# A change to a kernel

A Trainium2 kernel in raw Bass. Each change is traced through the code before it is run; then its result is given, and at the end why.

## The inputs

From the reference program:

~~~python
D_MODEL = 1024
BATCH = 1
SEQ = 256
DEPTH = 2
GRID_W = 64
CTX_LEN = 256
CHUNK = 128
NORM_EPS = 1e-6
ROPE_BASE = 10000.0
NEG_INF = -1e30
RET_HEADS = 4
RET_DK = 128
RET_DV = 256
RET_QK_W = RET_HEADS * RET_DK
RET_V_W = RET_HEADS * RET_DV
SSM_HEADS = 16
SSM_HEAD_DIM = 64
SSM_GROUPS = 2
SSM_STATE = 128
SSM_CONV = 3
SSM_INNER = SSM_HEADS * SSM_HEAD_DIM
SSM_BC_W = SSM_GROUPS * SSM_STATE
SSM_XBC_W = SSM_INNER + 2 * SSM_BC_W
ATT_HEADS = 8
ATT_KV_HEADS = 2
ATT_HEAD_DIM = 128
ATT_WINDOW = 128
ATT_BLOCK = 128
ATT_Q_W = ATT_HEADS * ATT_HEAD_DIM
ATT_KV_W = ATT_KV_HEADS * ATT_HEAD_DIM
N_BRANCH = 3
BRANCH_W = RET_V_W
D_FF = 2816
N_EXPERTS = 8
TOP_K = 2
MOE_BLOCK = 128
N_DENSE = (DEPTH + 1) // 2
N_MOE = DEPTH // 2
IN_SPLITS = (RET_QK_W, RET_QK_W, RET_V_W, RET_V_W, SSM_INNER, SSM_XBC_W, SSM_HEADS, ATT_Q_W, ATT_KV_W, ATT_KV_W, N_BRANCH * D_MODEL)
IN_W = sum(IN_SPLITS)
kernel_name = 'hybrid_ret_ssd_swa_moe_dit'
~~~

The reference program's inputs, by name, type and shape:

~~~text
x: float32 [1, 256, 1024]
c: float32 [1, 1024]
ctx: float32 [1, 256, 1024]
c_ctx: float32 [1024]
ada_w: float32 [2, 1024, 6144]
ada_b: float32 [2, 6144]
mix_norm_pre: float32 [2, 1024]
mix_norm_post: float32 [2, 1024]
ffn_norm_pre: float32 [2, 1024]
ffn_norm_post: float32 [2, 1024]
w_in: float32 [2, 1024, 10256]
ret_decay: float32 [2, 2, 4]
ssm_conv_w: float32 [2, 3, 1536]
ssm_conv_b: float32 [2, 1536]
ssm_dt_bias: float32 [2, 2, 16]
ssm_a_log: float32 [2, 2, 16]
ssm_d: float32 [2, 2, 16]
ssm_norm_w: float32 [2, 1024]
att_sink: float32 [2, 8]
w_branch: float32 [2, 3, 1024, 1024]
w_out: float32 [2, 1024, 1024]
ffn_w1: float32 [1, 1024, 2816]
ffn_w3: float32 [1, 1024, 2816]
ffn_w2: float32 [1, 2816, 1024]
moe_router: float32 [1, 1024, 8]
moe_w1: float32 [1, 8, 1024, 2816]
moe_w3: float32 [1, 8, 1024, 2816]
moe_w2: float32 [1, 8, 2816, 1024]
~~~

## The kernel

This version passes the check below. Parts that the changes do not touch are left out, as marked.

~~~python
from contextlib import ExitStack
import numpy as np
import concourse.bass as bass
from concourse import mybir
F32 = mybir.dt.float32
F32R = mybir.dt.float32r
ACT = mybir.ActivationFunctionType
ALU = mybir.AluOpType
AX = mybir.AxisListType
P = 128
D = 1024
KD = D // P
SEQ, CTX = 256, 256
NT = (SEQ + CTX) // P
TOK = NT * P
X_TILES, ALL_TILES = [2, 3], [0, 1, 2, 3]
DEPTH = 2
EPS = 1e-6
GRID_W = 64
BLK = 512
RH, DK, DV = 4, 128, 256
# ... lines 22 to 92 left out
def program(nc, t, dump=lambda *a: None):
    ctx = ExitStack()
    with ctx:
        top = [nc.sbuf_base + (-nc.sbuf_base) % 64]
        placed = {}
        def at(name, shape, dt, offset):
            if name not in placed:
                placed[name] = nc.alloc_sbuf_tensor_at(name, shape, dt, offset=offset)
            return placed[name]
# ... lines 102 to 120 left out
        xres = sb("xres", [P, NT, D])
        small = sb("small", [P, 128])
# ... lines 123 to 126 left out
        hT_at = top[0]
# ... lines 128 to 132 left out
        work = top[0]
        limit = nc.sbuf_usable_end - 64
        raw_loaded = [sem("raw_loaded0"), sem("raw_loaded1")]
        hi_ready, lo_ready, unit_used = sem("hi_ready"), sem("lo_ready"), sem("unit_used")
        x_in = [sem("ctx_in"), sem("x_in")]
        params_in = sem("params_in")
        dve_step, act_step, pool_step = Steps(sem("dve_step")), Steps(sem("act_step")), Steps(sem("pool_step"))
# ... lines 140 to 215 left out
        def project(pe, g, banks, tiles, src=None):
            for u in range(2):
                project_half(pe, g, u, banks, tiles, src)
        def project_half(pe, g, u, banks, tiles, src=None):
# ... lines 220 to 226 left out
            last.then_inc(unit_used, 1)
# ... lines 228 to 230 left out
        def stage_sem(name):
            guard = nc.semaphore(f"{name}_{stage_no[0]}")
            in_use.append((guard, guard.__enter__()))
            return in_use[-1][1]
# ... lines 235 to 266 left out
        def param_rows(eng, l, done):
            rows, nrows = row_bufs(l)
            for name, src in (("ada_b", t["ada_b"][l]), ("mix_pre", t["mix_norm_pre"][l]), ("ffn_pre", t["ffn_norm_pre"][l]),
                              ("conv_w", t["ssm_conv_w"][l].rearrange("w n -> (w n)")), ("conv_b", t["ssm_conv_b"][l])):
                eng.dma_start(rows[ROW[name]:ROW[name] + ROWS[name], :], src.rearrange("(a p) -> a p", p=P)).then_inc(done, 16)
# ... lines 272 to 276 left out
        def turn_params(pe, l, turned):
            rows, nrows = row_bufs(l)
# ... lines 279 to 284 left out
        def setup():
# ... lines 286 to 288 left out
            const_in, cond_in, row_in = (stage_sem(n) for n in ("const_in", "cond_in", "row_in"))
            turned, cond_turned, cond_out, summed, rows_out, ada_done = (
                stage_sem(n) for n in ("turned", "cond_turned", "cond_out", "summed", "rows_out", "ada_done"))
            unit_in = [stage_sem(f"ada_unit_in{i}") for i in range(8)]
            with nc.Block() as block:
                @block.sync
                def _(sp):
# ... lines 296 to 298 left out
                    for j, src in enumerate((t["ctx"], t["x"])):
                        sp.dma_start(xres[:, 2 * j:2 * j + 2, :], src[0].rearrange("(t p) d -> p t d", p=P)).then_inc(x_in[j], 16)
# ... lines 301 to 311 left out
                def _(act):
# ... lines 313 to 317 left out
                    for i in range(8):
                        act.wait_ge(summed, i + 1)
                        act.activation(row_buf[:, i % 2, :], ps[6 + i % 2][0:2, 0:256], ACT.Copy).then_inc(rows_out, 1)
                @block.tensor
                def _(pe):
# ... lines 323 to 326 left out
                    for i in range(9):
# ... lines 328 to 330 left out
                        if i:
                            n = i - 1
                            pe.wait_ge(rows_out, n + 1)
# ... lines 334 to 344 left out
        def other_params():
            turned = stage_sem("turned")
# ... lines 347 to 367 left out
            return cols[l][:, a:a + (n or ROWS[name])]
        def norm(l, tiles, which):
            A, B = gains[l][:, which, :, :], mods[l][:, 24 * which:24 * which + 8, :]
            n = len(tiles)
            xn = at("normed", [P, NT, D], F32, work)
# ... lines 373 to 386 stand in the diff
                        act.wait_ge(turned, d + 1)
                        if d >= 2:
                            act.wait_ge(parts, d - 1)
                        segs = [(0, 2 * P, 1), (2 * P, TOK, 0)] if n == NT else [(0, 2 * P, 0)]
                        for s, (a, b, c) in enumerate(segs):
                            ins = act.activation(tmp[:, d % 2, a:b], ps[d][:, a:b], ACT.Identity,
                                                 scale=A[:, d, c:c + 1], bias=B[:, d, c:c + 1])
                        ins.then_inc(affine, 1)
# ... lines 395 to 401 stand in the diff
                    dve_step(dve, dve.reciprocal(rstd[:, :], rstd[:, :]))
                    for tile in tiles:
                        dve.tensor_scalar(xn[:, tile, :], xres[:, tile, :], rstd[:, tile:tile + 1], None,
                                          ALU.mult).then_inc(normed, 1)
                    for d in range(KD):
# ... lines 407 to 409 left out
                        dve.tensor_tensor(hT[1][:, d, lo * P:hi * P], tmp[:, d % 2, 0:w],
                                          hT[0][:, d, lo * P:hi * P].bitcast(F32), ALU.subtract).then_inc(parts, 1)
                @block.tensor
                def _(pe):
                    pe.wait_ge(normed, n)
                    for d in range(KD):
                        for j, tile in enumerate(tiles):
                            last = pe.transpose(ps[d][:, j * P:(j + 1) * P], xn[:, tile, d * P:(d + 1) * P], ident)
                        last.then_inc(turned, 1)
            end_stage()
        def ssm_project(l):
# ... lines 421 to 429 left out
            (acc_set, conv_done, u_ready, turned, turned_out, dt_copied, dt_turned, dt_act,
             dt_dve, cum_sum, cum_out, exps_done) = (stage_sem(s) for s in names)
# ... lines 432 to 436 left out
            with nc.Block() as block:
# ... lines 438 to 444 left out
                def _(act):
                    split_hi(act, a1 + 1)
                    for n in range(3):
# ... lines 448 to 454 left out
                        act.wait_ge(unit_used, a1 + 2 * n + 2)
# ... lines 456 to 471 left out
                def _(dve):
                    def conv(n):
                        for i in range(4 * n, 4 * n + 4):
# ... lines 475 to 480 left out
                            dve.scalar_tensor_tensor(o[:, :, :-1], s[:, :, 1:], cw[:, 24 + i:25 + i], o[:, :, :-1],
                                                     ALU.mult, ALU.add).then_inc(conv_done, 1)
# ... lines 483 to 486 left out
                    dve.wait_ge(unit_used, a0 + 1)
# ... lines 488 to 495 left out
                    dve.tensor_scalar(tmp1[:, :], dta[:, :], 1.0, None, ALU.add).then_inc(dt_dve, 1)
# ... lines 497 to 520 left out
                def _(pe):
# ... lines 522 to 533 left out
                    last.then_inc(unit_used, 1)
                    for n in range(3):
# ... lines 536 to 539 left out
                        for u in range(2):
# ... lines 541 to 549 left out
                            last.then_inc(unit_used, 1)
# ... lines 551 to 585 left out
        def ssm_mix(l, tiles, ada_chunks):
# ... lines 587 to 626 left out
            with nc.Block() as block:
# ... lines 628 to 651 left out
                def _(dve):
# ... lines 653 to 675 left out
                    def add_intra(n):
# ... lines 677 to 680 left out
                        dve.tensor_tensor(yo, yo, ps[5 + 2 * (n % 2)][:, :], ALU.add).then_inc(intra_out, 1)
# ... lines 682 to 690 left out
                    for s, d, g in steps:
# ... lines 692 to 697 left out
                        if (s, d, g) in inters:
# ... lines 699 to 703 left out
                            dve.tensor_tensor(yo, yo, pt, ALU.add).then_inc(inter_out, 1)
                            n_in += 1
                        if s < NT - 1:
# ... lines 707 to 710 left out
                            if s:
                                dve.tensor_tensor(st, st, ps[n_up % 2][:, :], ALU.add).then_inc(update_out, 1)
# ... lines 713 to 778 left out
        def turn_to_outT(pe, src, tiles, f_range, ready, turned, parts, banks=range(8)):
            nb = len(banks)
            for f in f_range:
                if ready is not None:
                    pe.wait_ge(*ready(f))
                if f >= nb:
                    pe.wait_ge(parts, f - nb + 1)
# ... lines 786 to 788 left out
        def outT_hi(act, tiles, f, turned, hi_out, scale=1.0, banks=range(8)):
            lo, n = tiles[0] * P, len(tiles) * P
            act.wait_ge(turned, f + 1)
            act.activation(outT[0][:, f, lo:lo + n], ps[banks[f % len(banks)]][:, 0:n], ACT.Identity if not isinstance(scale, float) else ACT.Copy,
                           scale=scale).then_inc(hi_out, 1)
        def outT_lo(dve, tiles, f, hi_out, parts, scale=1.0, banks=range(8)):
            lo, n = tiles[0] * P, len(tiles) * P
            dve.wait_ge(hi_out, f + 1)
            dve.scalar_tensor_tensor(outT[1][:, f, lo:lo + n], ps[banks[f % len(banks)]][:, 0:n], scale,
                                     outT[0][:, f, lo:lo + n].bitcast(F32), ALU.mult, ALU.subtract).then_inc(parts, 1)
        LATE_BANKS = [4, 5, 6, 7]
        def ssm_gate(l, tiles):
# ... lines 801 to 803 left out
            junk = at("squares_junk", [P, 512], F32, work + 24576)
            gated, silu_out, squared, roots, scaled, turned, hi_out, parts = (
                stage_sem(s) for s in ("gated", "silu_out", "squared", "roots", "scaled", "turned", "hi_out", "parts"))
            ssq = small[:, 8:16]
            n = len(tiles)
            lo = 2 * tiles[0]
            with nc.Block() as block:
# ... lines 811 to 817 left out
                def _(act):
                    for g in range(SG):
                        for u in range(2):
                            split_hi(act, a0 + 2 * g + u + 2)
                        act.wait_ge(unit_used, a0 + 2 * g + 2)
                        if g:
                            act.wait_ge(gated, n)
                        for j in range(n):
                            act.activation(gate[:, j, :], ps[4 * g + j][:, :], ACT.Silu).then_inc(silu_out, 1)
                        for j, tile in enumerate(tiles):
# ... lines 828 to 834 stand in the diff
                        split_hi(act, a0 + 2 * SG + u + 2)
                    for f in range(KD):
                        outT_hi(act, tiles, f, turned, hi_out, norm_cols[l][:, 16 + f:17 + f], LATE_BANKS)
                @block.vector
                def _(dve):
                    for g in range(SG):
                        for j, tile in enumerate(tiles):
# ... lines 842 to 844 left out
                    dve.wait_ge(squared, 1)
                    dve.tensor_scalar(ssq[:, lo:8], ssq[:, lo:8], 1.0 / 512, EPS, ALU.mult, ALU.add).then_inc(roots, 1)
                    dve.wait_ge(roots, 2)
                    dve_step(dve, dve.reciprocal(ssq[:, lo:8], ssq[:, lo:8]))
                    for g in range(SG):
                        for tile in tiles:
                            yo = y[:, tile, g * 512:(g + 1) * 512]
                            ins = dve.tensor_scalar(yo, yo, ssq[:, 2 * tile + g:2 * tile + g + 1], None, ALU.mult)
                        ins.then_inc(scaled, 1)
                    for f in range(KD):
                        outT_lo(dve, tiles, f, hi_out, parts, norm_cols[l][:, 16 + f:17 + f], LATE_BANKS)
                @block.tensor
                def _(pe):
# ... lines 858 to 862 left out
                    turn_to_outT(pe, y, tiles, range(KD), lambda f: (scaled, f // 4 + 1), turned, parts, LATE_BANKS)
            end_stage()
        def merge(l, branch, tiles, first):
# ... lines 866 to 868 left out
            gate_out, merged_out = stage_sem("gate_out"), stage_sem("merged_out")
# ... lines 870 to 872 left out
            with nc.Block() as block:
# ... lines 874 to 880 left out
                def _(act):
                    for b in range(2):
# ... lines 883 to 885 left out
                        act.wait_ge(unit_used, a0 + 4 * b + 2)
# ... lines 887 to 891 left out
                def _(dve):
                    for b in range(2):
                        dve.wait_ge(unit_used, a0 + 4 * b + 4)
                        for j, tile in enumerate(tiles):
# ... lines 896 to 899 left out
                            else:
                                pt = part[:, j % 2, :]
                                dve_step(dve, dve.tensor_tensor(pt, gate[:, b, j, :], ps[4 + j][:, :], ALU.mult))
                                dve.tensor_tensor(out, out, pt, ALU.add).then_inc(merged_out, 1)
# ... lines 904 to 914 left out
        def rope(dve, out, src, tile, table, n_heads, tmp, axial):
            half = 32 if axial else 64
            pairs = n_heads * (2 if axial else 1)
            def parts(a):
# ... lines 919 to 967 left out
        def decays_dve(dve, l, lg_dve, lg_act, exps_done, decay_done):
# ... lines 969 to 972 left out
            dve.tensor_scalar(t2, t2, 1.0, None, ALU.add).then_inc(lg_dve, 1)
# ... lines 974 to 979 left out
            dve.tensor_tensor(decay[:, :, :], tmp[:, 0:4, :], tmp[:, 4:8, :], ALU.add).then_inc(decay_done, 1)
            dve.wait_ge(decay_done, 1)
        def ret_project(l, q_tiles):
# ... lines 983 to 985 left out
            out, turned, turned_out = stage_sem("out"), stage_sem("turned"), stage_sem("turned_out")
            lg_dve, lg_act, exps_done, decay_done = (stage_sem(n) for n in ("lg_dve", "lg_act", "exps_done", "decay_done"))
# ... lines 988 to 990 left out
            with nc.Block() as block:
# ... lines 992 to 998 left out
                def _(act):
                    decays_act(act, lg_dve, lg_act, exps_done)
                    for n in range(4):
                        for u in range(2):
                            split_hi(act, a0 + 2 * n + u + 2)
                        if n >= 2:
                            act.wait_ge(unit_used, a0 + 2 * n + 2)
# ... lines 1006 to 1145 left out
        def ret_gate(l, tiles):
# ... lines 1147 to 1149 left out
            junk = at("ret_junk", [P, DV], F32, work + 8192)
            squared, roots, silu_out, gated, turned, hi_out, parts = (
                stage_sem(s) for s in ("squared", "roots", "silu_out", "gated", "turned", "hi_out", "parts"))
            ssq = small[:, 0:16]
            n, lo = len(tiles), 4 * tiles[0]
            with nc.Block() as block:
# ... lines 1156 to 1162 left out
                def _(act):
                    for tile in tiles:
                        for h in range(RH):
                            ins = act.activation(junk[:, :], o[:, tile, h * DV:(h + 1) * DV], ACT.Square,
                                                 accum_out=ssq[:, 4 * tile + h:4 * tile + h + 1])
# ... lines 1168 to 1215 left out
        def att_project(l, q_tiles):
# ... lines 1217 to 1225 left out
            with nc.Block() as block:
# ... lines 1227 to 1233 left out
                def _(act):
                    for n in range(3):
                        for u in range(2):
                            split_hi(act, a0 + 2 * n + u + 2)
                        for i in range(turns[n], turns[n + 1]):
# ... lines 1239 to 1242 left out
                            act.activation(dst[:, lo:TOK], ps[bank0[n] + m][:, 0:TOK - lo], ACT.Copy).then_inc(turned_out, 1)
                @block.vector
                def _(dve):
                    for n in range(3):
                        w = heads_of[n] * AD
                        dve.wait_ge(unit_used, a0 + 2 * n + 2)
# ... lines 1249 to 1279 left out
        def att_mix(l, tiles):
# ... lines 1281 to 1283 left out
            scores, maxed, exp_done, summed, normed, turned, turned_out, summed_v, hi_out, parts = (
                stage_sem(s) for s in ("scores", "maxed", "exp_done", "summed", "normed", "turned", "turned_out", "summed_v", "hi_out", "parts"))
# ... lines 1286 to 1292 left out
            with nc.Block() as block:
                @block.scalar
                def _(act):
                    def exponentials(n):
                        w = keys(jobs[n][0]) * P
                        act.wait_ge(maxed, n + 1)
                        for h in range(AG):
                            act.activation(pr[:, n % 2, h, 0:w], ps[h][:, 0:w], ACT.Exp, bias=sc(0, n)[:, h:h + 1],
                                           accum_out=sc(2, n)[:, h:h + 1]).then_inc(exp_done, 1)
# ... lines 1302 to 1304 left out
                    for n, (tile, kv) in enumerate(jobs):
                        for k in range(keys(tile)):
                            act.wait_ge(turned, n_turn + 1)
                            act.activation(pT[:, k, :], ps[4 + k % 2][:, :], ACT.Copy).then_inc(turned_out, 1)
# ... lines 1309 to 1312 left out
                        act.activation(outT[0][:, 4 * kv:4 * kv + 4, tile * P:(tile + 1) * P],
                                       ps[6 + n % 2][:, :].rearrange("p (h t) -> p h t", h=AG), ACT.Copy).then_inc(hi_out, 1)
                @block.vector
                def _(dve):
# ... lines 1317 to 1342 left out
                    def tail(n):
                        tile, kv = jobs[n]
                        dve.wait_ge(hi_out, n + 1)
                        s = slice(tile * P, (tile + 1) * P)
                        dve.tensor_tensor(outT[1][:, 4 * kv:4 * kv + 4, s], ps[6 + n % 2][:, :].rearrange("p (h t) -> p h t", h=AG),
                                          outT[0][:, 4 * kv:4 * kv + 4, s].bitcast(F32), ALU.subtract).then_inc(parts, 1)
# ... lines 1349 to 1359 left out
                def _(pe):
# ... lines 1361 to 1371 left out
                    for n, (tile, kv) in enumerate(jobs):
# ... lines 1373 to 1383 left out
                        if n >= 2:
                            pe.wait_ge(parts, n - 1)
# ... lines 1386 to 1391 left out
        def post_rows_pe(pe, l, which, conds, rows_sum, rows_out, banks):
            for i, c in enumerate(conds):
                for half in range(2):
                    m = 2 * i + half
                    if m >= len(banks):
                        pe.wait_ge(rows_out, m - len(banks) + 1)
                    for d in range(4):
                        w = gains[l][:, 2 + which, 4 * half + d, c:c + 1].to_broadcast([P, P])
                        last = pe.matmul(ps[banks[m % len(banks)]][:, d * P:(d + 1) * P], w, ident, start=True, stop=True)
                    last.then_inc(rows_sum, 1)
        def post_rows_act(act, rows, conds, rows_sum, rows_out, banks):
            for i, c in enumerate(conds):
                for half in range(2):
                    m = 2 * i + half
# ... lines 1406 to 1441 stand in the diff
                    loads(sp, f"out{l}")
                @block.gpsimd
                def _(pool):
                    splits_lo(pool, f"out{l}")
                @block.scalar
                def _(act):
                    post_rows_act(act, rows, conds, rows_sum, rows_out, [0, 1, 2, 3])
                    for f in range(KD):
# ... lines 1450 to 1466 stand in the diff
                    pe.wait_ge(rows_out, 2 * len(conds))
                    turn_to_outT(pe, merged, tiles, range(KD), None, turned, parts)
                    pe.wait_ge(parts, KD)
                    for b in range(2):
                        project(pe, a0 + 2 * b, [4 * b + j for j in range(n)], tiles, outT)
            end_stage()
        def ffn_tensors():
            gT = [at(f"ffn_gT_{n}", [P, FT, TOK], F32R, outT_at + i * FT * TOK * 4) for i, n in enumerate(("hi", "lo"))]
            return gT, outT_at + 2 * FT * TOK * 4
        def ffn_up():
# ... lines 1477 to 1481 left out
            silu_out, g_done, chain = stage_sem("silu_out"), stage_sem("g_done"), stage_sem("chain")
# ... lines 1483 to 1485 left out
            with nc.Block() as block:
                @block.sync
                def _(sp):
                    with sp.Fori(0, rounds - 2) as i:
                        for u, w in enumerate((w1, w3)):
# ... lines 1491 to 1502 left out
                def _(act):
                    act.sem_inc(silu_out, 2)
                    with act.Fori(0, rounds) as i:
                        for u in range(2):
                            g = a0 + 2 + u
                            act.wait_ge(raw_loaded[g % 2], 16 * (g // 2 + 1) + 16 * i)
                            act.wait_ge(unit_used, 2 * i + g - 1)
                            act.activation(flat(whi, g), flat(raw, g), ACT.Copy).then_inc(hi_ready, 1)
# ... lines 1511 to 1515 left out
                def _(dve):
                    dve.sem_inc(g_done, 2)
                    with dve.Fori(0, rounds) as i:
                        dve.wait_ge(unit_used, 2 * i + a0 + 2)
# ... lines 1520 to 1528 left out
                def _(pe):
                    with pe.Fori(0, rounds) as i:
                        for u in range(2):
# ... lines 1532 to 1538 left out
                                    last = three(pe, ps[2 * u + j][:, :], a, [h[:, k, :] for h in hT], k == 0, k == KD - 1)
                            last.then_inc(unit_used, 1)
            end_stage()
        def ffn_down(l):
            a0, b0 = span["ffn_down"]
# ... lines 1544 to 1553 stand in the diff
                    loads(sp, "ffn_down")
                @block.gpsimd
                def _(pool):
                    splits_lo(pool, "ffn_down")
                @block.scalar
                def _(act):
# ... lines 1560 to 1573 stand in the diff
                    pe.wait_ge(rows_out, 4)
                    for g in range(a0, b0):
                        pe.wait_ge(lo_ready, g + 1)
                        wh, wl = view(whi, g), view(wlo, g)
                        for k in range(2):
                            kk = 2 * (g - a0) + k
                            for tile in ALL_TILES:
# ... lines 1581 to 1585 left out
                        last.then_inc(unit_used, 1)
            end_stage()
        R0 = ring_at
        RAW_RING, RING, AHEAD = 6, 3, 2
        moe_raw = at("moe_raw", [P, RAW_RING, 2048], F32, R0)
        moe_hi = at("moe_unit_hi", [P, RING, 2048], F32R, R0 + RAW_RING * 8192)
        moe_lo = at("moe_unit_lo", [P, RING, 2048], F32R, R0 + (RAW_RING + RING) * 8192)
        M0 = R0 + (RAW_RING + 2 * RING) * 8192
        htok = [at(f"moe_h_{n}", [P, 2, D], F32R, M0 + 8192 * i) for i, n in enumerate(("hi", "lo"))]
# ... lines 1595 to 1605 left out
        plan += [(w2, 2 * j, 2, 0, D) for j in range(FT // 2)]
# ... lines 1607 to 1617 left out
        def moe_route(l):
            rows = at("moe_rows", [P, 2, D], F32, work)
            xn = at("moe_xn", [P, 2, D], F32, work + 8192)
            wr = at("router", [P, KD, NE], F32, work + 16384)
            wr2 = [at(f"router_{n}", [P, KD, NE], F32R, work + 16640 + 256 * i) for i, n in enumerate(("hi", "lo"))]
# ... lines 1623 to 1633 stand in the diff
            gain, shift = gains[l][:, 1, :, 0:1], mods[l][:, 24:32, 0:1]
            with nc.Block() as block:
                @block.sync
                def _(sp):
                    sp.dma_start(wr[:, :, :], t["moe_router"][0].rearrange("(k p) n -> p k n", p=P)).then_inc(router_in, 16)
                    for v in range(RAW_RING):
                        load_moe(sp, 0, 0, v)
# ... lines 1641 to 1648 stand in the diff
                        act.wait_ge(rows_sum, m + 1)
                        act.activation(rows[:, m // 2, (m % 2) * 512:(m % 2 + 1) * 512], ps[m][:, :], ACT.Copy).then_inc(rows_out, 1)
                    for f in range(KD):
                        act.wait_ge(turned, f + 1)
                        act.activation(hT[0][:, f, 2 * P:TOK], ps[f][:, 0:2 * P], ACT.Copy).then_inc(hi_out, 1)
                    act.wait_ge(logits_out, 2)
                    for j in range(2):
                        ins = act.activation(ex[:, j, :], lg[:, j, :], ACT.Exp, bias=negm[:, j:j + 1])
                    ins.then_inc(exps, 1)
                @block.vector
                def _(dve):
# ... lines 1660 to 1666 stand in the diff
                    dve.wait_ge(rows_out, 4)
                    for j in range(2):
                        h = xn[:, j, :]
                        dve_step(dve, dve.scalar_tensor_tensor(h, xres[:, 2 + j, :], ssq[:, j:j + 1], rows[:, 0, :], ALU.mult, ALU.mult))
                        dve.tensor_tensor(h, h, rows[:, 1, :], ALU.add).then_inc(h_done, 1)
                        dve.wait_ge(h_done, j + 1)
                        dve_step(dve, dve.tensor_copy(htok[0][:, j, :], h))
                        dve_step(dve, dve.tensor_tensor(htok[1][:, j, :], h, htok[0][:, j, :].bitcast(F32), ALU.subtract))
                    for f in range(KD):
                        dve.wait_ge(hi_out, f + 1)
                        dve.tensor_tensor(hT[1][:, f, 2 * P:TOK], ps[f][:, 0:2 * P], hT[0][:, f, 2 * P:TOK].bitcast(F32),
                                          ALU.subtract).then_inc(parts, 1)
# ... lines 1679 to 1683 left out
                    for j in range(2):
# ... lines 1685 to 1689 left out
                        dve_step(dve, dve.tensor_tensor(cmp[:, j, 1, :], cmp[:, j, 1, :], const("before"), ALU.mult))
                        dve_step(dve, dve.tensor_tensor(cmp[:, j, 0, :], cmp[:, j, 0, :], cmp[:, j, 1, :], ALU.add))
                        dve_step(dve, dve.tensor_reduce(sel[:, j, :], gt, AX.X, ALU.add))
# ... lines 1693 to 1696 left out
                    dve_step(dve, dve.tensor_reduce(ssum, ex, AX.X, ALU.add))
                    dve_step(dve, dve.reciprocal(ssum, ssum))
# ... lines 1699 to 1701 left out
                    for r in range(2):
# ... lines 1703 to 1705 left out
                        dve.scalar_tensor_tensor(slot_of[:, :, s], pos, -float(r * P), sel, ALU.add, ALU.subtract)
# ... lines 1707 to 1711 left out
                def _(pe):
                    for i, cols_of_row in enumerate((gain, shift)):
                        for half in range(2):
# ... lines 1715 to 1717 left out
                            last.then_inc(rows_sum, 1)
                    pe.wait_ge(h_done, 2)
# ... lines 1720 to 1723 left out
                    pe.wait_ge(parts, KD)
# ... lines 1725 to 1737 left out
        yacc = at("moe_y", [P, NT, D], F32, M0 + 17408 - 2 * D * 4)
        def moe_experts():
# ... lines 1740 to 1761 left out
            (hi_m, lo_dve, lo_pool, used, pick_ready, gathered, xe_act, xe_dve, put_sum,
             put_out, ws_out, silu_out, g_done, turned, hi_out, lo_done, ye_out, ye_ready,
             combined, added, dve_loop, slot_free) = (stage_sem(s) for s in names)
# ... lines 1765 to 1768 left out
            def hi(act, i, x, v):
                act.wait_ge(raw_m[raw_slot(x, v)], 16 * (2 * U // RAW_RING) * i + 16 * ((U * x + v) // RAW_RING + 1))
                act.activation(moe_hi[:, v % RING, :], moe_raw[:, raw_slot(x, v), :], ACT.Copy).then_inc(hi_m, 1)
# ... lines 1772 to 1814 left out
            def add_combined(dve, n, c):
                dve.wait_ge(combined, 4 * n + c + 1)
                a = yacc[:, 2 + c // 2, (c % 2) * 512:(c % 2 + 1) * 512]
                dve.tensor_tensor(a, a, ps[4 + c % 2][:, :], ALU.add).then_inc(added, 1)
            with nc.Block() as block:
# ... lines 1820 to 1844 left out
                def _(act):
# ... lines 1846 to 1853 left out
                    with act.Fori(0, passes * (NE // 2)) as i:
                        for x in range(2):
                            n = 2 * i + x
                            for u in range(U):
                                act.wait_ge(used, U * n + u + 1)
                                hi(act, i, x, u + AHEAD)
                                if u == 3:
                                    act.wait_ge(put_sum, n + 1)
                                    act.activation(put[:, :], ps[4][:, 0:2 * P], ACT.Copy).then_inc(put_out, 1)
                                for b in range(NB):
# ... lines 1864 to 1867 left out
                                    if u == turn_after[b] + 1:
                                        k = 4 if b < NB - 1 else 2
                                        act.wait_ge(turned, NB * n + b + 1)
                                        act.activation(gT[0][:, 4 * b:4 * b + k, :],
                                                       ps[4 + b % 2][:, 0:k * P].rearrange("p (k s) -> p k s", k=k),
                                                       ACT.Copy).then_inc(hi_out, 1)
# ... lines 1874 to 1878 left out
                            act.activation(ytmp[:, 512:D], ps[7][:, :], ACT.Copy, scale=w_slot[:, 0:1]).then_inc(ye_out, 1)
                @block.vector
                def _(dve):
# ... lines 1882 to 1893 left out
                    with dve.Fori(0, passes * (NE // 2)) as i:
                        for x in range(2):
                            n = 2 * i + x
                            step = LoopSteps(dve_loop, 1, n)
                            for u in range(U):
# ... lines 1899 to 1905 left out
                                for b in range(NB):
# ... lines 1907 to 1912 left out
                                    if u == turn_after[b] + 2:
                                        k = 4 if b < NB - 1 else 2
                                        dve.wait_ge(hi_out, NB * n + b + 1)
# ... lines 1916 to 1990 left out
                    pe.wait_ge(xe_dve, passes * (2 * NE) + 2)
                    pe.wait_ge(ye_ready, passes * NE + 1)
                    for c in range(4):
                        combine(pe, passes * NE, c)
# ... lines 1995 to 2004 stand in the diff
                    for j in range(2):
                        sp.wait_ge(x_out, j + 1)
                        sp.dma_start(t["out"][0, j * P:(j + 1) * P, :], xres[:, 2 + j, :]).then_inc(stored, 16)
                    sp.wait_ge(stored, 32)
# ... lines 2009 to 2019 stand in the diff
            end_stage()
        setup()
        for l in range(DEPTH):
            tiles = ALL_TILES if l == 0 else X_TILES
            norm(l, ALL_TILES, 0)
# ... lines 2025 to 2038 left out
            if l == 0:
                norm(l, ALL_TILES, 1)
# ... lines 2041 to 2050 left out
def kernel(**inputs):
# ... lines 2052 to 2057 left out
    t["out"] = nc.dram_tensor("out", (1, SEQ, D), F32, kind="ExternalOutput").ap()
# ... lines 2059 to 2070 left out
~~~

## The check

Each version is built for the chip and then run in the instruction-level simulator with its race detector on. The run must end, and the outputs must be finite and agree with the reference within bounds. A version can fail by a data race, a semaphore race, a deadlock, NaN or inf, wrong values, a read of memory that it has not written, or a refusal by the build. The simulator fills memory that was never written with NaN and refuses most reads of bytes that still belong to an earlier tile.

## Change 1, to the kernel above

~~~diff
--- before.py
+++ after.py
@@ -373,14 +373,15 @@
             tmp = at("affine", [P, 2, TOK], F32, work + NT * D * 4)
             squares, roots, normed, turned, affine, parts = (
                 stage_sem(s) for s in ("squares", "roots", "normed", "turned", "affine", "parts"))
-            ssq, rstd = small[:, 0:4], small[:, 4:8]
+            ssq, rstd = small[:, 8:12], small[:, 4:8]
             with nc.Block() as block:
                 @block.scalar
                 def _(act):
-                    for tile in tiles:
-                        act.wait_ge(x_in[tile // 2], 16)
-                        act.activation(xn[:, tile, :], xres[:, tile, :], ACT.Square,
-                                       accum_out=ssq[:, tile:tile + 1]).then_inc(squares, 1)
+                    if l == 0 and which == 0:
+                        for tile in tiles:
+                            act.wait_ge(x_in[tile // 2], 16)
+                            act.activation(xn[:, tile, :], xres[:, tile, :], ACT.Square,
+                                           accum_out=ssq[:, tile:tile + 1]).then_inc(squares, 1)
                     act.wait_ge(roots, 1)
                     act.activation(rstd[:, :], rstd[:, :], ACT.Sqrt).then_inc(roots, 1)
                     for d in range(KD):
@@ -395,7 +396,8 @@
                 @block.vector
                 def _(dve):
                     lo, hi = tiles[0], tiles[-1] + 1
-                    dve.wait_ge(squares, n)
+                    if l == 0 and which == 0:
+                        dve.wait_ge(squares, n)
                     dve_step(dve, dve.memset(rstd[:, :], 1.0))
                     dve.tensor_scalar(rstd[:, lo:hi], ssq[:, lo:hi], 1.0 / D, EPS, ALU.mult, ALU.add).then_inc(roots, 1)
                     dve.wait_ge(roots, 2)
@@ -828,7 +830,7 @@
                             act.wait_ge(gated, n * g + j + 1)
                             act_step(act, act.activation(junk[:, :], y[:, tile, g * 512:(g + 1) * 512], ACT.Square,
                                                          accum_out=ssq[:, 2 * tile + g:2 * tile + g + 1]))
-                    act.activation(small[:, 16:17], small[:, 0:1], ACT.Copy).then_inc(squared, 1)
+                    act.activation(small[:, 16:17], ssq[:, lo:lo + 1], ACT.Copy).then_inc(squared, 1)
                     act.wait_ge(roots, 1)
                     act.activation(ssq[:, lo:8], ssq[:, lo:8], ACT.Sqrt).then_inc(roots, 1)
                     for u in range(2):
@@ -1406,36 +1408,58 @@
                     act.wait_ge(rows_sum, m + 1)
                     act.activation(rows[:, c, half * 512:(half + 1) * 512], ps[banks[m % len(banks)]][:, :],
                                    ACT.Copy).then_inc(rows_out, 1)
-        def post_norm_act(act, yb, tiles, ssq, junk, y_out, squared, roots):
-            for j, tile in enumerate(tiles):
-                act.wait_ge(y_out, 2 * j + 2)
-                act_step(act, act.activation(junk[:, :], yb[:, tile, :], ACT.Square, accum_out=ssq[:, tile:tile + 1]))
-            act.activation(small[:, 126:127], small[:, 125:126], ACT.Copy).then_inc(squared, 1)
-            act.wait_ge(roots, 1)
-            lo = tiles[0]
-            act.activation(ssq[:, lo:NT], ssq[:, lo:NT], ACT.Sqrt).then_inc(roots, 1)
-        def post_norm_dve(dve, yb, rows, tiles, ssq, squared, roots, rows_out, n_rows, x_out):
-            lo = tiles[0]
-            dve.wait_ge(squared, 1)
-            dve.tensor_scalar(ssq[:, lo:NT], ssq[:, lo:NT], 1.0 / D, EPS, ALU.mult, ALU.add).then_inc(roots, 1)
-            dve.wait_ge(roots, 2)
-            dve_step(dve, dve.reciprocal(ssq[:, lo:NT], ssq[:, lo:NT]))
+        post_sq, x_sq = small[:, 0:8], small[:, 8:12]
+        def post_norm_act(act, yb, tiles, junk, y_out, squared, means, roots, x_out=None, x_squared=None):
+            n = len(tiles)
+            for b in range(2):
+                for j in range(n + 1):
+                    if j < n:
+                        tile, m = tiles[j], n * b + j
+                        act.wait_ge(y_out, m + 1)
+                        if m >= 2:
+                            act.wait_ge(squared, m - 1)
+                        act.activation(junk[:, m % 2, :], yb[:, tile, b * 512:(b + 1) * 512], ACT.Square,
+                                       accum_out=post_sq[:, 2 * tile + b:2 * tile + b + 1]).then_inc(squared, 1)
+                    if b and j:
+                        s = 2 * tiles[j - 1]
+                        act.wait_ge(means, j)
+                        act.activation(post_sq[:, s:s + 1], post_sq[:, s:s + 1], ACT.Sqrt).then_inc(roots, 1)
+            if x_out is not None:
+                act.wait_ge(squared, 2 * n)
+                for j, tile in enumerate(tiles):
+                    act.wait_ge(x_out, j + 1)
+                    if j:
+                        act.wait_ge(x_squared, j)
+                    act.activation(junk[:, :, :].rearrange("p a b -> p (a b)"), xres[:, tile, :], ACT.Square,
+                                   accum_out=x_sq[:, tile:tile + 1]).then_inc(x_squared, 1)
+        def post_norm_dve(dve, yb, rows, tiles, squared, means, roots, rows_out, n_rows, x_out):
+            n = len(tiles)
             dve.wait_ge(rows_out, n_rows)
-            for tile in tiles:
-                yt = yb[:, tile, :]
-                dve_step(dve, dve.scalar_tensor_tensor(yt, yt, ssq[:, tile:tile + 1], rows[:, 1 if tile < 2 else 0, :],
-                                                       ALU.mult, ALU.mult))
-                dve.tensor_tensor(xres[:, tile, :], xres[:, tile, :], yt, ALU.add).then_inc(x_out, 1)
+            for j in range(n + 1):
+                if j < n:
+                    s = 2 * tiles[j]
+                    dve.wait_ge(squared, n + j + 1)
+                    dve_step(dve, dve.tensor_scalar(post_sq[:, s:s + 1], post_sq[:, s:s + 1], post_sq[:, s + 1:s + 2], 1.0 / D,
+                                                    ALU.add, ALU.mult))
+                    dve.tensor_scalar(post_sq[:, s:s + 1], post_sq[:, s:s + 1], EPS, None, ALU.add).then_inc(means, 1)
+                if j:
+                    tile = tiles[j - 1]
+                    r = post_sq[:, 2 * tile:2 * tile + 1]
+                    dve.wait_ge(roots, j)
+                    dve_step(dve, dve.reciprocal(r, r))
+                    yt = yb[:, tile, :]
+                    dve_step(dve, dve.scalar_tensor_tensor(yt, yt, r, rows[:, 1 if tile < 2 else 0, :], ALU.mult, ALU.mult))
+                    dve.tensor_tensor(xres[:, tile, :], xres[:, tile, :], yt, ALU.add).then_inc(x_out, 1)
         def out_project(l, tiles):
             a0, b0 = span[f"out{l}"]
             yb = at("y_out", [P, NT, D], F32, work)
             rows = at("post_rows", [P, 2, D], F32, work + 16384)
-            junk = at("post_junk", [P, D], F32, work + 24576)
+            junk = at("post_junk", [P, 2, 512], F32, work + 24576)
             conds = [1, 0] if len(tiles) == NT else [0]
             n = len(tiles)
-            rows_sum, rows_out, turned, hi_out, parts, y_out, squared, roots, x_out = (
-                stage_sem(s) for s in ("rows_sum", "rows_out", "turned", "hi_out", "parts", "y_out", "squared", "roots", "x_out"))
-            ssq = small[:, 0:4]
+            names = ("rows_sum", "rows_out", "turned", "hi_out", "parts", "y_out", "squared", "means", "roots", "x_out", "x_squared")
+            (rows_sum, rows_out, turned, hi_out, parts, y_out, squared, means, roots, x_out, x_squared) = (
+                stage_sem(s) for s in names)
             with nc.Block() as block:
                 @block.sync
                 def _(sp):
@@ -1450,17 +1474,16 @@
                         outT_hi(act, tiles, f, turned, hi_out)
                     for g in range(a0 + 2, b0 + 2):
                         split_hi(act, g)
-                    post_norm_act(act, yb, tiles, ssq, junk, y_out, squared, roots)
+                    post_norm_act(act, yb, tiles, junk, y_out, squared, means, roots, x_out, x_squared)
                 @block.vector
                 def _(dve):
-                    dve_step(dve, dve.memset(small[:, 125:126], 0.0))
                     for f in range(KD):
                         outT_lo(dve, tiles, f, hi_out, parts)
-                    dve.wait_ge(unit_used, a0 + 4)
-                    for j, tile in enumerate(tiles):
-                        for b in range(2):
+                    for b in range(2):
+                        dve.wait_ge(unit_used, a0 + 2 * b + 2)
+                        for j, tile in enumerate(tiles):
                             dve.tensor_copy(yb[:, tile, b * 512:(b + 1) * 512], ps[4 * b + j][:, :]).then_inc(y_out, 1)
-                    post_norm_dve(dve, yb, rows, tiles, ssq, squared, roots, rows_out, 2 * len(conds), x_out)
+                    post_norm_dve(dve, yb, rows, tiles, squared, means, roots, rows_out, 2 * len(conds), x_out)
                 @block.tensor
                 def _(pe):
                     post_rows_pe(pe, l, 0, conds, rows_sum, rows_out, [0, 1, 2, 3])
@@ -1544,10 +1567,9 @@
             gT, free = ffn_tensors()
             yb = at("ffn_y", [P, NT, D], F32, hT_at)
             rows = at("ffn_rows", [P, 2, D], F32, hT_at + 16384)
-            junk = at("ffn_junk", [P, D], F32, hT_at + 24576)
-            rows_sum, rows_out, y_out, squared, roots, x_out = (
-                stage_sem(s) for s in ("rows_sum", "rows_out", "y_out", "squared", "roots", "x_out"))
-            ssq = small[:, 0:4]
+            junk = at("ffn_junk", [P, 2, 512], F32, hT_at + 24576)
+            rows_sum, rows_out, y_out, squared, means, roots, x_out, x_squared = (
+                stage_sem(s) for s in ("rows_sum", "rows_out", "y_out", "squared", "means", "roots", "x_out", "x_squared"))
             with nc.Block() as block:
                 @block.sync
                 def _(sp):
@@ -1560,14 +1582,14 @@
                     post_rows_act(act, rows, [1, 0], rows_sum, rows_out, [0, 1, 2, 3])
                     for g in range(a0 + 2, b0 + 2):
                         split_hi(act, g)
-                    post_norm_act(act, yb, ALL_TILES, ssq, junk, y_out, squared, roots)
+                    post_norm_act(act, yb, ALL_TILES, junk, y_out, squared, means, roots, x_out, x_squared)
                 @block.vector
                 def _(dve):
                     dve.wait_ge(unit_used, b0)
-                    for tile in ALL_TILES:
-                        for b in range(2):
+                    for b in range(2):
+                        for tile in ALL_TILES:
                             dve.tensor_copy(yb[:, tile, b * 512:(b + 1) * 512], ps[2 * tile + b][:, :]).then_inc(y_out, 1)
-                    post_norm_dve(dve, yb, rows, ALL_TILES, ssq, squared, roots, rows_out, 4, x_out)
+                    post_norm_dve(dve, yb, rows, ALL_TILES, squared, means, roots, rows_out, 4, x_out)
                 @block.tensor
                 def _(pe):
                     post_rows_pe(pe, l, 1, [1, 0], rows_sum, rows_out, [0, 1, 2, 3])
@@ -1623,11 +1645,11 @@
             lg = at("logits", [P, 2, NE], F32, work + 17152)
             cmp = at("compare", [P, 2, 2, NE * NE], F32, work + 17280)
             sc = at("route_scratch", [P, 64], F32, work + 18304)
-            names = ("router_in", "squares", "roots", "rows_sum", "rows_out", "h_done", "turned", "hi_out", "parts",
+            names = ("router_in", "roots", "rows_sum", "rows_out", "h_done", "turned", "hi_out", "parts",
                      "logits_sum", "logits_out", "exps", "sel_done", "counted")
-            (router_in, squares, roots, rows_sum, rows_out, h_done, turned, hi_out, parts,
+            (router_in, roots, rows_sum, rows_out, h_done, turned, hi_out, parts,
              logits_sum, logits_out, exps, sel_done, counted) = (stage_sem(s) for s in names)
-            ssq = small[:, 0:2]
+            ssq = x_sq[:, 2:4]
             negm, ssum, most = sc[:, 0:2], sc[:, 2:4], sc[:, 4:5]
             ex = sc[:, 16:32].rearrange("p (j e) -> p j e", j=2)
             sel = sc[:, 32:48].rearrange("p (j e) -> p j e", j=2)
@@ -1641,8 +1663,6 @@
                     sp.wait_ge(router_in, 16)
                 @block.scalar
                 def _(act):
-                    for j in range(2):
-                        act.activation(xn[:, j, :], xres[:, 2 + j, :], ACT.Square, accum_out=ssq[:, j:j + 1]).then_inc(squares, 1)
                     act.wait_ge(roots, 1)
                     act.activation(ssq, ssq, ACT.Sqrt).then_inc(roots, 1)
                     for m in range(4):
@@ -1660,7 +1680,6 @@
                     dve.wait_ge(router_in, 16)
                     dve_step(dve, dve.tensor_copy(wr2[0][:, :, :], wr[:, :, :]))
                     dve_step(dve, dve.tensor_tensor(wr2[1][:, :, :], wr[:, :, :], wr2[0][:, :, :].bitcast(F32), ALU.subtract))
-                    dve.wait_ge(squares, 2)
                     dve.tensor_scalar(ssq, ssq, 1.0 / D, EPS, ALU.mult, ALU.add).then_inc(roots, 1)
                     dve.wait_ge(roots, 2)
                     dve_step(dve, dve.reciprocal(ssq, ssq))
@@ -1995,10 +2014,9 @@
             end_stage()
         def finish(l):
             rows = at("last_rows", [P, 2, D], F32, R0)
-            junk = at("last_junk", [P, D], F32, R0 + 8192)
-            rows_sum, rows_out, y_out, squared, roots, x_out, stored = (
-                stage_sem(s) for s in ("rows_sum", "rows_out", "y_out", "squared", "roots", "x_out", "stored"))
-            ssq = small[:, 0:4]
+            junk = at("last_junk", [P, 2, 512], F32, R0 + 8192)
+            rows_sum, rows_out, y_out, squared, means, roots, x_out, stored = (
+                stage_sem(s) for s in ("rows_sum", "rows_out", "y_out", "squared", "means", "roots", "x_out", "stored"))
             with nc.Block() as block:
                 @block.sync
                 def _(sp):
@@ -2009,11 +2027,11 @@
                 @block.scalar
                 def _(act):
                     post_rows_act(act, rows, [0], rows_sum, rows_out, [0, 1, 2, 3])
-                    post_norm_act(act, yacc, X_TILES, ssq, junk, y_out, squared, roots)
+                    post_norm_act(act, yacc, X_TILES, junk, y_out, squared, means, roots)
                 @block.vector
                 def _(dve):
                     dve.sem_inc(y_out, 4)
-                    post_norm_dve(dve, yacc, rows, X_TILES, ssq, squared, roots, rows_out, 2, x_out)
+                    post_norm_dve(dve, yacc, rows, X_TILES, squared, means, roots, rows_out, 2, x_out)
                 @block.tensor
                 def _(pe):
                     post_rows_pe(pe, l, 1, [0], rows_sum, rows_out, [0, 1, 2, 3])
~~~

### Trace

1. Hunks in order.
 - `norm`: `ssq` moves from `small[:, 0:4]` to `small[:, 8:12]`. The squares and both their waits now exist only for `l == 0 and which == 0`.
 - `ssm_gate`: the signalling Copy reads `ssq[:, lo:lo + 1]` instead of `small[:, 0:1]`.
 - Post-norm helpers: new `post_sq = small[:, 0:8]` and `x_sq = small[:, 8:12]`. Half-row squares go through a two-slot junk. New semaphores are `means` and `x_squared`, and a pass squares the updated `xres`.
 - `out_project`: junk becomes `[P, 2, 512]`, there are 11 semaphores, the memset of column 125 goes, and the bank copies run b-outer with a wait per b.
 - `ffn_down`: the same junk shape, copies b-outer from banks `2 * tile + b`.
 - `moe_route`: squares removed, `ssq = x_sq[:, 2:4]`, 13 semaphores.
 - `finish`: junk, `means`, and no `x_out` passed to the scalar side.

2. Names and space. `out_project` lists 11 names and unpacks 11. `ffn_down` has 8 and 8, `moe_route` 13 and 13, `finish` 8 and 8. Each junk stays 2·512·4 = 4096 bytes, the same as `[P, D]`. `x_sq` is defined in `program` before `moe_route` uses it. Columns 125 and 126 lose both the memset and the Copy in the printed lines.

3. `norm`, first call. ScalarE waits `x_in[tile // 2]` ≥ 16 and squares four tiles into columns 8..11. VectorE waits `squares` ≥ 4, then writes `rstd` (4..7) from `ssq`. The old order is preserved and the column ranges are disjoint.

4. `norm`, later calls. Removed waits: `x_in`, and `squares` ≥ n. Who writes columns 8..11? For `norm(0, ., 1)` it is `out_project(0)` with four tiles, by `accum_out=x_sq[:, tile:tile + 1]`. For `norm(1, ., 0)` it is `ffn_down(0)` with `ALL_TILES`. Each is the last update of `xres` before the read in the printed lines. The last `x_squared` increment has no waiter. The last `xres` add with `then_inc(x_out, 1)` in `out_project` had none either and is read by the next stage, so both depend on the stage boundary. Its body is left out, but the consumed `xres` takes the same crossing. The scratch write to `xn` disappears, and VectorE writes all of `xn` before `normed` reaches n.

5. Can a gate stage overwrite `x_sq` while it is live? `ssm_gate` uses `small[:, 8:16]` and `ret_gate` uses `small[:, 0:16]`. They run after `norm` has copied the statistics into `rstd` and `hT`, and before `out_project` writes `x_sq` anew. The call lines 2025 to 2038 and 2041 to 2050 are left out. The data flow (gates fill `outT`, merge, then out projection) gives that order.

6. `ssm_gate` Copy. With `norm` no longer writing column 0, a read of `small[:, 0:1]` would have met unwritten bytes. The new source is column 8 + lo. For all tiles lo = 0 and for `X_TILES` lo = 4. Both are `2 * tiles[0] + 0`, written by the g = 0 square and waited on by `act_step`. VectorE's in-place update waits `squared`, raised when the Copy completes, so there is no overwrite under the read.

7. `out_project` copies. b = 0: VectorE waits `unit_used` ≥ a0+2. `project(pe, a0 + 0, [0..3])` raises it once per half, so both halves into banks 0..3 are complete. It reads banks 0..3 while TensorE writes 4..7. b = 1 waits a0+4, the old value. Is another engine still in banks 4..7? TensorE waited `parts` ≥ KD, and `outT_lo` follows `outT_hi`, so both readers have finished. `yb` is now written during the second projection. It lies at `work`..+16384, whereas the projection reads `outT` and the weight units. Placement lines 123 to 126 and 128 to 132 are left out. `outT_at` is named apart from `work`, and `rows`, also in `work`, already had to survive the `outT` writes.

8. `y_out` order. In `out_project`, copy (b, j) is increment n·b+j+1. ScalarE waits `m + 1` with m = n·b+j. n = 4: (0,0)→1, (1,0)→5, (1,3)→8. `ffn_down` has the same loop order after `unit_used` ≥ b0. `finish` gives 4 at once, and m tops out at 3, needing 4.

9. Junk slots. m = 0, 1 use slots 0, 1. m = 2 waits `squared` ≥ 1, so m = 0 is done; m = 7 waits ≥ 6, so m = 5 is done. The `xres` pass uses both slots, first waiting `squared` ≥ 2n, then `x_squared` ≥ j before each rewrite. The rearranged view is 1024 contiguous elements.

10. Handshake, n = 4, b = 1.
 - ScalarE issues m = 4 at j = 0. At j = 1 it issues m = 5 and then waits `means` ≥ 1.
 - VectorE at j = 0 waits `squared` ≥ 5, which covers m = 0 and m = 4, and raises `means` to 1. At j = 1 it waits `squared` ≥ 6 (already issued), raises `means` to 2, then waits `roots` ≥ 1.
 - Middle: ScalarE j = 2 issues m = 6 and waits `means` ≥ 2, available.
 - Last: ScalarE j = 4 waits `means` ≥ 4, raised by VectorE j = 3 after `squared` ≥ 8. VectorE j = 4 waits `roots` ≥ 4.
 No cycle. For n = 2 the last values are `squared` 4, `means` 2, `roots` 2. Each of these semaphores has one incrementing engine.

11. Statistic columns. VectorE forms `(post_sq[s] + post_sq[s+1]) * 1/D`, one fp32 pointer scalar and one immediate, which is legal. `dve_step` waits before the EPS add. Sqrt follows `means`, the reciprocal follows `roots`, and `dve_step` precedes its use as a scalar. The Trainium skill's VectorE page warns that a `[P,1]` statistic read by the next VectorE instruction without a semaphore is stale. Each such pair here has one. Square accumulators of other tiles touch other columns.

12. `yt` in place. Could ScalarE still read it, or VectorE's own copy be unfinished? Both squares of that tile are covered by `squared` ≥ n+j+1, and each square followed its copy's `y_out`. `xres` tile j is squared after `x_out` ≥ j+1, while VectorE may write only tile j+1 or later.

13. `moe_route`. Columns 10 and 11 come from `out_project(1)` over tiles 2 and 3, matching `ssq[:, j:j + 1]` with `xres[:, 2 + j, :]`. ScalarE's Sqrt waits `roots` ≥ 1; VectorE waits 2. Dropping the squares also drops the scratch write to `xn`, which VectorE fills before reading.

14. `finish` passes no `x_out`, so the extra pass is skipped. The `x_out` waits of 1 and 2 on the store side match two tiles. Values: the sum of two half-row squares over D plus EPS equals the former mean up to rounding.

15. Weighing. No fault follows from the printed lines. The riskiest new access is the cross-stage read of `small[:, 8:12]`; it is closed by the `accum_out=x_sq[:, tile:tile + 1]` writes in the immediately preceding producer, with the unseen stage boundary as residual doubt. The change is expected to pass.

Verdict before the run: it passes the check (chance of passing: 88 in 100).

### Result

The version passed the check.

## Why change 1 passed

A near version read memory that it had not written, or went out of bounds:

~~~text
RuntimeError: Attempt to read data for sbuf tensor small_62 (id: 19) accessed memory that's uninitialized
~~~

From that version to this one:

~~~diff
--- before.py
+++ after.py
@@ -831,5 +831,5 @@
                             act_step(act, act.activation(junk[:, :], y[:, tile, g * 512:(g + 1) * 512], ACT.Square,
                                                          accum_out=ssq[:, 2 * tile + g:2 * tile + g + 1]))
-                    act.activation(small[:, 16:17], small[:, 0:1], ACT.Copy).then_inc(squared, 1)
+                    act.activation(small[:, 16:17], ssq[:, lo:lo + 1], ACT.Copy).then_inc(squared, 1)
                     act.wait_ge(roots, 1)
                     act.activation(ssq[:, lo:8], ssq[:, lo:8], ACT.Sqrt).then_inc(roots, 1)
~~~

The weakest place is the signalling Copy in `ssm_gate`, which reads one column of `small` only so that it can raise `squared`. In the passing kernel before the change it read `small[:, 0:1]`. The first `norm` had written that column, because its `ssq` was `small[:, 0:4]` and tile 0 used `accum_out=ssq[:, tile:tile + 1]`.

This change moves `norm`'s statistics to `small[:, 8:12]`, and `rstd` covers only columns 4 to 7, so `norm` no longer writes column 0. The near version kept the Copy from column 0. It stopped with "accessed memory that's uninitialized" on `small_62`. The message names the tensor but not the instruction; the Copy is the only line that differs, so it is the reader.

The version here reads `ssq[:, lo:lo + 1]`, with `ssq = small[:, 8:16]` and `lo = 2 * tiles[0]`. That is column 8 for all tiles and column 12 for `X_TILES`. In both cases the g = 0 square of the first tile has just written it, through `act_step`.

The deciding rule is the stated check: a version can fail by a read of memory that it has not written, and the Copy's plain float32 read of column 0 is such a read. On a chip, the copied value goes to `small[:, 16:17]`, which no printed line reads, so the near version's fault would likely be harmless there; not run.

The trace in hindsight. The forecast was right. Step 6 decided it: it saw that `norm` no longer writes column 0 and recounted the new source as column 8 or 12, written by the g = 0 square. The near version's message confirms that danger. Steps 4, 5 and 7 leaned on left-out lines: the body of the stage end, the calls between `norm` and the out projection, and the placement of `work` and `outT_at`. The pass settles those doubts for the simulator only. Step 15 named the cross-stage read of `small[:, 8:12]` as riskiest, while the place shown to break was the Copy of step 6.

To carry over. When a statistic moves to other columns of a shared scratch tensor, look for every remaining read of the old columns, dummy reads that only carry a semaphore included. For each one, name the write that comes before its first run.
